# A change to a kernel

A Trainium2 kernel in Tile. Each change is traced through the code before it is run; then its result is given, and at the end why.

## The inputs

From the reference program:

~~~python
D_MODEL = 2048
BATCH = 1
SEQ = 512
DEPTH = 1
CHUNK = 64
Q_BLOCK = 128
D_SSM = D_MODEL // 2
SSD_HEADDIM = 64
SSD_HEADS = D_SSM // SSD_HEADDIM
SSD_GROUPS = 2
SSD_STATE = 128
SSD_CONV = 4
SSD_CONV_DIM = D_SSM + 2 * SSD_GROUPS * SSD_STATE
MLA_V = 128
MLA_HEADS = (D_MODEL - D_SSM) // MLA_V
MLA_NOPE = 128
MLA_ROPE = 64
MLA_Q_RANK = 512
MLA_KV_RANK = 256
ROPE_THETA = 10000.0
D_IN_PROJ = D_SSM + SSD_CONV_DIM + SSD_HEADS + MLA_Q_RANK + MLA_KV_RANK + MLA_ROPE
D_FF = 5632
FFN_CONV = 3
PLE_DIM = 256
NORM_EPS = 1e-6
kernel_name = "hybrid_ssd_mla_convffn_ple_block"
~~~

The reference program's inputs, by name, type and shape:

~~~text
x: float32 [1, 512, 2048]
p: float32 [1, 1, 512, 256]
positions: int32 [1, 512]
mix_norm_w: float32 [1, 2048]
w_in: float32 [1, 2048, 3408]
conv_w: float32 [1, 4, 1536]
conv_b: float32 [1, 1536]
dt_bias: float32 [1, 16]
a_log: float32 [1, 16]
d_skip: float32 [1, 16]
ssd_norm_w: float32 [1, 1024]
q_a_norm_w: float32 [1, 512]
w_q_b: float32 [1, 512, 1536]
kv_a_norm_w: float32 [1, 256]
w_kv_b: float32 [1, 256, 2048]
w_out: float32 [1, 2048, 2048]
ffn_norm_w: float32 [1, 2048]
w_ffn_up: float32 [1, 2048, 11264]
ffn_conv_w: float32 [1, 3, 11264]
ffn_conv_b: float32 [1, 11264]
w_ffn_down: float32 [1, 5632, 2048]
ple_norm_w: float32 [1, 2048]
w_ple_gate: float32 [1, 2048, 2048]
b_ple_gate: float32 [1, 2048]
w_ple_proj: float32 [1, 256, 2048]
ple_post_norm_w: float32 [1, 2048]
final_norm_w: float32 [2048]
~~~

## The kernel

This version passes the check below. Parts that the changes do not touch are left out, as marked.

~~~python
import math
from contextlib import ExitStack
import concourse.bass as bass
import concourse.tile as tile
from concourse import mybir
from concourse._compat import with_exitstack
F32 = mybir.dt.float32
F32R = mybir.dt.float32r
I32 = mybir.dt.int32
AF = mybir.ActivationFunctionType
ALU = mybir.AluOpType
AX = mybir.AxisListType
P = 128
S = 512
NT = S // P
DM = 2048
KT = DM // P
D_SSM = 1024
NH = 16
HD = 64
CH = 64
NST = 128
QR = 512
KVR = 256
MH = 8
NOPE = 128
ROPE = 64
VD = 128
DFF = 5632
PLE = 256
EPS = 1e-6
SCALE = 1.0 / math.sqrt(NOPE + ROPE)
BIG = 3.0e38
PI = 3.1415925
RND = 12582912.0
INV710 = 0.0014084508238220826
D710 = 6.0288706728107443e-05
INV2PI = 0.15915494309189535
C2A = 6.28125
C2B = 0.0019350051879882812
C2C = 3.019915981956753e-07
_LAYOUT = [
    ("ident", 128), ("mixg", 16), ("ones", 128), ("mhalf", 4),
    ("strict", 128), ("tri", 128), ("minmask", 128), ("freq", 1), ("sgn", 1),
    ("ffng", 16), ("pleg", 16), ("qag", 4), ("kvag", 2), ("ssdg", 8),
    ("convw", 48), ("convb", 12), ("dskip", 8), ("dtb", 1), ("alog", 1),
    ("fcw", 264), ("fcb", 88),
]
_OFF = {}
_o = 0
for _n, _w in _LAYOUT:
    _OFF[_n] = (_o, _w)
    _o += _w
NCONST = _o
NEARLY = 128 + 16 + 128 + 4
@with_exitstack
def block_kernel(ctx, tc, ins, out, dbg=None, stop=None):
    nc = tc.nc
    PS = bass.MemoryType.PSUM
    x, p, positions, consts = ins["x"], ins["p"], ins["positions"], ins["consts"]
    w_in, w_q_b, w_kv_b, w_out = ins["w_in"], ins["w_q_b"], ins["w_kv_b"], ins["w_out"]
    w_up, w_down = ins["w_ffn_up"], ins["w_ffn_down"]
    w_gate, w_proj = ins["w_ple_gate"], ins["w_ple_proj"]
    cpool = ctx.enter_context(tc.tile_pool(name="cpool", bufs=1))
    small = ctx.enter_context(tc.tile_pool(name="small", bufs=1))
    wpool = ctx.enter_context(tc.tile_pool(name="wpool", bufs=1))
    spool = ctx.enter_context(tc.tile_pool(name="spool", bufs=57))
    dpool = ctx.enter_context(tc.tile_pool(name="dpool", bufs=1, space=bass.MemoryType.DRAM))
    psum = ctx.enter_context(tc.tile_pool(name="psum", bufs=8, space=PS))
    cnt = [0]
    def nm(s):
        cnt[0] += 1
        return f"{s}_{cnt[0]}"
    def slot(name, dt=F32):
        return spool.tile([P, 512], dt, tag="s", name=nm(name))
    def bank(name):
        return psum.tile([P, 512], F32, tag="ps", name=nm(name))
    def tiny(name, w=4, bufs=6):
        return small.tile([P, w], F32, tag=f"t{w}_{bufs}", name=nm(name), bufs=bufs)
    def D(name, ap):
        if dbg is not None:
            dbg(nc, name, ap)
    cst = cpool.tile([P, NCONST], F32, name="cst")
    nc.scalar.dma_start(cst[:, :NEARLY], consts[:, :NEARLY])
    def C(name, a=0, b=None):
        o, w = _OFF[name]
        return cst[:, o + a:o + (w if b is None else b)]
    ident = C("ident")
    ones = C("ones")
    onesr = cpool.tile([P, P], F32R, name="onesr")
    nc.vector.tensor_copy(onesr, ones)
    def shaped(t, shape):
        if len(shape) == 2:
            return t[:, :shape[0] * shape[1]].rearrange("p (a b) -> p a b", a=shape[0])
        return t[:, :shape[0]]
    def wload(src, shape):
        raw = wpool.tile([P, 1024], F32, tag="raw", name=nm("raw"), bufs=3)
        v = shaped(raw, shape)
        nc.sync.dma_start(v, src)
        return v
    def wparts(shape):
        hi = wpool.tile([P, 1024], F32R, tag="hi", name=nm("whi"), bufs=3)
        lo = wpool.tile([P, 1024], F32R, tag="lo", name=nm("wlo"), bufs=3)
        return shaped(hi, shape), shaped(lo, shape)
    def wsplit(src, shape):
        raw = wload(src, shape)
        hi, lo = wparts(shape)
        nc.scalar.copy(hi, raw)
        nc.vector.tensor_tensor(lo, raw, hi.bitcast(F32), ALU.subtract)
        return hi, lo
    def wunit(w, k0, nk, c0, ncol):
        return wsplit(w[k0 * P:(k0 + nk) * P, c0:c0 + ncol].rearrange("(k p) c -> p k c", p=P),
                      (nk, ncol))
    class Stream:
        def __init__(self, specs):
            self.specs, self.i = specs, 0
            self.nxt = wunit(*specs[0])
        def get(self):
            cur = self.nxt
            self.i += 1
            self.nxt = wunit(*self.specs[self.i]) if self.i < len(self.specs) else None
            return cur
    def acc3(ps, a, b, first, last):
        nc.tensor.matmul(ps, a[0], b[0], start=first, stop=False)
        nc.tensor.matmul(ps, a[0], b[1], start=False, stop=False)
        nc.tensor.matmul(ps, a[1], b[0], start=False, stop=last)
    def cols(w, k, m):
        return w[0][:, k, m * P:(m + 1) * P], w[1][:, k, m * P:(m + 1) * P]
    def split(src, name, new=None):
        hi = (new or slot)(name + "h", F32R)
        lo = (new or slot)(name + "l", F32R)
        nc.scalar.copy(hi, src)
        nc.vector.tensor_tensor(lo, src, hi.bitcast(F32), ALU.subtract)
        return hi, lo
    def split_gain(src, g, name):
        hi = slot(name + "h", F32R)
        lo = slot(name + "l", F32R)
        nc.scalar.activation(hi, src, AF.Copy, scale=g)
        nc.vector.scalar_tensor_tensor(lo, src, g, hi.bitcast(F32), ALU.mult, ALU.subtract)
        return hi, lo
    class SumSq:
        def __init__(self, name):
            self.name, self.n, self.acc = name, 0, None
        def add(self, src):
            sq = slot(self.name + "sq")
            nc.scalar.activation(sq, src, AF.Square)
            if self.n == 0:
                self.acc = sq
            else:
                nc.gpsimd.tensor_tensor(self.acc, self.acc, sq, ALU.add)
            self.n += 1
        def tok(self, dim):
            ps = bank(self.name + "ss")
            for t in range(NT):
                nc.tensor.matmul(ps[:, t:t + 1], self.acc[:, t * P:(t + 1) * P], ones[:, 0:1],
                                 start=True, stop=True)
            ms = tiny("ms")
            nc.vector.tensor_scalar(ms, ps[:, :NT], 1.0 / dim, EPS, ALU.mult, ALU.add)
            self.rt = tiny("rt")
            nc.gpsimd.tensor_tensor(self.rt, ms, C("mhalf"), ALU.pow)
            return self.rt
        def diag(self):
            hi = small.tile([P, NT], F32R, tag="rth", name=nm("rth"), bufs=2)
            lo = tiny("rtl")
            nc.vector.tensor_copy(hi, self.rt)
            nc.vector.tensor_tensor(lo, self.rt, hi.bitcast(F32), ALU.subtract)
            self.dg = []
            for v in (hi.bitcast(F32), lo):
                d = slot("dg", F32R)
                nc.vector.tensor_tensor(d.rearrange("p (t q) -> p t q", t=NT),
                                        ident.unsqueeze(1).to_broadcast([P, NT, P]),
                                        v.unsqueeze(2).to_broadcast([P, NT, P]), ALU.mult)
                self.dg.append(d)
        def bcast(self):
            pb = bank(self.name + "bc")
            for i in range(2):
                nc.tensor.matmul(pb, onesr, self.dg[i], start=i == 0, stop=i == 1)
            rb = slot(self.name + "rb")
            nc.scalar.copy(rb, pb)
            return rb
    def drive(main, filler):
        debt = 0.0
        for wait in main:
            debt += wait
            while debt > 0.0 and filler is not None:
                d = next(filler, None)
                if d is None:
                    filler = None
                else:
                    debt -= d
    xd = dpool.tile([KT, P, S], F32, name="xd")
    ph1 = ctx.enter_context(ExitStack())
    ext = ph1.enter_context(tc.tile_pool(name="ext1", bufs=1))
    def eslot(name, dt=F32):
        return ext.tile([P, 512], dt, tag="e", name=nm(name), bufs=8)
    xg = []
    n0 = SumSq("n0")
    idle = slot("idle", mybir.dt.bfloat16)
    nc.vector.memset(idle, 0.0)
    nc.scalar.activation(slot("idle")[:, :8], idle[:, :8], AF.Copy, scale=0.0)
    pwarm = bank("warm")
    for _ in range(8):
        nc.tensor.matmul(pwarm, idle[:, :P], idle, start=True, stop=True)
    psA = [bank(f"pa{m}") for m in range(7)]
    wA = []
    xr = [None]
    def prep_x(kt):
        if kt == 0:
            xr[0] = shaped(wpool.tile([P, 1024], F32, tag="raw", name=nm("raw"), bufs=3), (NT, 256))
            for i in range(2):
                nc.sync.dma_start(xr[0][:, :, i * P:(i + 1) * P],
                                  x[:, i * P:(i + 1) * P].rearrange("(t p) f -> p t f", p=P))
        elif kt % 2 == 0:
            xr[0] = wload(x[:, kt * P:(kt + 2) * P].rearrange("(t p) f -> p t f", p=P), (NT, 256))
        pt = bank("xt")
        for t in range(NT):
            nc.tensor.transpose(pt[:, t * P:(t + 1) * P], xr[0][:, t, (kt % 2) * P:(kt % 2 + 1) * P], ident)
        xg.append(split_gain(pt, C("mixg", kt, kt + 1), "xg"))
        xt = slot("xt")
        nc.vector.tensor_copy(xt, pt)
        nc.gpsimd.dma_start(xd[kt], xt)
        n0.add(xt)
    def prep_w(kt):
        raw = wload(w_in[kt * P:(kt + 1) * P, 2560:3408], (848,))
        hi, lo = wparts((848,))
        for a, b, o in (((0, 256, 16), (256, 832, 16)) if kt == 0 else ((0, 832, 16),)) + ((832, 848, -832),):
            nc.scalar.copy(hi[:, a:b], raw[:, a + o:b + o])
            nc.vector.tensor_tensor(lo[:, a:b], raw[:, a + o:b + o], hi[:, a:b].bitcast(F32), ALU.subtract)
        wA.append((hi, lo))
    lead = 3
    nx = nw = 0
    for kt in range(KT):
        while nx < min(KT, kt + 1 + min(lead, kt + 1)):
            prep_x(nx)
            nx += 1
        while nw < min(KT, kt + 2):
            prep_w(nw)
            nw += 1
        if kt == 3:
            nc.sync.dma_start(cst[:, NEARLY:], consts[:, NEARLY:])
        if kt == KT - 1:
            n0.tok(DM)
            n0.diag()
        hi, lo = wA[kt]
        for m in range(7):
            if kt == KT - 1 and m == 5:
                rb0 = n0.bcast()
            c0, c1 = m * P, min(848, (m + 1) * P)
            acc3(psA[m][:c1 - c0], (hi[:, c0:c1], lo[:, c0:c1]), xg[kt], kt == 0, kt == KT - 1)
    order = [4, 5, 0, 1, 2, 3] + [-4, -3, -2, -1]
    st = Stream([(w_in, u * 4, 4, 1024 + g * 256, 256) for g in order for u in range(4)])
    nq, nk = SumSq("nq"), SumSq("nk")
    qa, kva = [], []
    for m in range(6):
        t = slot("qa")
        nc.vector.tensor_tensor(t, psA[m], rb0, ALU.mult)
        (qa if m < 4 else kva).append(t)
        (nq if m < 4 else nk).add(t)
    kd = slot("kd")
    nc.vector.tensor_tensor(kd[:80], psA[6][:80], rb0[:80], ALU.mult)
    D("qa", qa[0])
    D("kd", kd[:80])
    def softplus_dt():
# ... lines 264 to 268 left out
        ax = slot("ax")
        nc.vector.scalar_tensor_tensor(ax[:16], xb[:16], -1.0, xb[:16], ALU.mult, ALU.max)
        ex = slot("ex")
        nc.scalar.activation(ex[:16], ax[:16], AF.Exp, scale=-1.0)
        ea = tiny("ea", 1)
        nc.scalar.activation(ea[:16], C("alog")[:16], AF.Exp)
        den = slot("den")
# ... lines 276 to 283 left out
        nc.vector.scalar_tensor_tensor(pl[:16], pl[:16], 1.0, ex[:16], ALU.add, ALU.mult)
        nc.vector.tensor_scalar(xb[:16], xb[:16], 0.0, None, ALU.max)
        nc.vector.scalar_tensor_tensor(dta[:16], pl[:16], 2.0, xb[:16], ALU.mult, ALU.add)
        nc.vector.tensor_scalar(dta[32:48], dta[:16], ea[:16], -1.0, ALU.mult, ALU.mult)
# ... lines 288 to 290 left out
    xs = ext.tile([P, 8, S], F32, tag="big", name="xs", bufs=1)
# ... lines 292 to 294 left out
    def conv_x(j, ps):
        u = slot("u")
        nc.vector.tensor_tensor(u, ps, rb0, ALU.mult)
        o = slot("cv")
        cw = C("convw", j * 4, j * 4 + 4)
        nc.scalar.activation(o, u, AF.Identity, scale=cw[:, 3:4], bias=C("convb", j, j + 1))
        for d in (1, 2, 3):
            nc.vector.scalar_tensor_tensor(o[:, d:], u[:, :S - d], cw[:, 3 - d:4 - d], o[:, d:],
                                           ALU.mult, ALU.add)
        if j < 8:
            dst = xs[:, j]
        else:
            dst = slot("bc")
            bc[j - 8] = dst
        nc.scalar.activation(dst, o, AF.Silu)
        conv_done.add(j)
    def in_proj_rest():
        for g in order:
            ps = [bank("pd"), bank("pd")]
            for u in range(4):
                w = st.get()
                for m in range(2):
                    for k in range(4):
                        acc3(ps[m], cols(w, k, m), xg[u * 4 + k], u == 0 and k == 0, u == 3 and k == 3)
                if u == 3:
                    for m in range(2):
                        if g >= 0:
                            conv_x(g * 2 + m, ps[m])
                        else:
                            j = (g + 4) * 2 + m
                            zt[j] = slot("z")
                            nc.vector.tensor_tensor(zt[j], ps[m], rb0, ALU.mult)
                yield 5.2
    def rope_tables():
        posi = slot("posi", I32)
        nc.sync.dma_start(posi, positions[0:1, :].to_broadcast([P, S]))
        ang = slot("ang")
        nc.vector.tensor_copy(ang, posi)
        nc.vector.tensor_scalar(ang, ang, C("freq"), None, ALU.mult)
        q1 = slot("q1")
        nc.vector.tensor_scalar(q1, ang, INV710, RND, ALU.mult, ALU.add)
        nc.vector.tensor_scalar(q1, q1, RND, None, ALU.subtract)
        q1h = slot("q1h", F32R)
        nc.vector.tensor_copy(q1h, q1)
        q1l = slot("q1l")
        nc.vector.tensor_tensor(q1l, q1, q1h.bitcast(F32), ALU.subtract)
        nc.vector.scalar_tensor_tensor(ang, q1h.bitcast(F32), -710.0, ang, ALU.mult, ALU.add)
        nc.vector.scalar_tensor_tensor(ang, q1l, -710.0, ang, ALU.mult, ALU.add)
# ... lines 343 to 345 left out
        nc.vector.tensor_scalar(q3, q3, INV2PI, RND, ALU.mult, ALU.add)
        nc.vector.tensor_scalar(q3, q3, RND, None, ALU.subtract)
        for cc in (C2A, C2B, C2C):
            nc.vector.scalar_tensor_tensor(ang, q3, -cc, ang, ALU.mult, ALU.add)
# ... lines 350 to 353 left out
        nc.scalar.activation(cost, ang, AF.Sin, scale=0.5)
# ... lines 355 to 357 left out
        return sint, cost
    def rotate(dst, src, rows, co, si):
        tmp = slot("rt")
        for b0 in range(0, rows, 64):
            nc.vector.tensor_tensor(tmp[b0:b0 + 32], src[b0 + 32:b0 + 64], si[b0 + 32:b0 + 64], ALU.mult)
            nc.vector.tensor_tensor(tmp[b0 + 32:b0 + 64], src[b0:b0 + 32], si[b0:b0 + 32], ALU.mult)
        nc.vector.tensor_tensor(dst[:rows], src[:rows], co[:rows], ALU.mult)
        nc.vector.tensor_tensor(dst[:rows], dst[:rows], tmp[:rows], ALU.add)
    A = {}
# ... lines 367 to 389 left out
    def mla_split():
        A["kg"] = [split_gain(kva[j], C("kvag", j, j + 1), "kg") for j in range(2)]
        yield 0.0
        A["qg"] = [split_gain(qa[j], C("qag", j, j + 1), "qg") for j in range(4)]
        yield 3.0
# ... lines 395 to 400 left out
    dtt = small.tile([P, 4, 64], F32, name="dtt")
    cda = small.tile([P, 8, 16], F32, name="cda")
    dtt = small.tile([P, NT, 64], F32, name="dtt")
    cda = small.tile([P, NT, 16], F32, name="cda")
    adh = small.tile([P, NT, 16], F32R, name="adh")
    adl = small.tile([P, NT, 16], F32, name="adl")
    strictr = cpool.tile([P, P], F32R, name="strictr")
# ... lines 408 to 421 left out
    def h3(t, h=8):
        return t.rearrange("p (h d) -> p h d", h=h)
    def ssd_group(g):
        G = {}
# ... lines 426 to 428 left out
        def seg_a(q):
# ... lines 430 to 451 left out
            bt = v["bt"] = small.tile([P, P], F32, tag="bt", name=nm("bt"), bufs=2)
            nc.scalar.copy(bt, pb[:, :P])
            cbm = v["cbm"] = small.tile([P, P], F32, tag="cbm", name=nm("cbm"), bufs=2)
# ... lines 455 to 555 left out
    for _ in dense:
# ... lines 557 to 577 left out
    def mla_pair(hp):
# ... lines 579 to 635 left out
        def scores(i):
            rr = slice(i * 64, i * 64 + 64)
            for qb in range(NT):
                qs = slice(qb * P, (qb + 1) * P)
                n = (qb + 1) * P
                ps = bank("psc")
                if qb == 0:
                    nc.tensor.matmul(ps[:, :n], qf[i][:, qs], kf[i][:, :n], start=True, stop=False)
                    nc.tensor.matmul(ps[:, :n], qf[2][rr, qs], kr[rr, :n], start=False, stop=True)
                else:
                    acc3(ps[:, :n], (qn[i][0][:, qs], qn[i][1][:, qs]),
                         (kn[i][0][:, :n], kn[i][1][:, :n]), True, False)
                    nc.tensor.matmul(ps[:, :n], qst[i][:, qs], krh[:, :n], start=False, stop=False)
                    nc.tensor.matmul(ps[:, :n], qst[i][rr, qs], krl[rr, :n], start=False, stop=True)
                nc.vector.tensor_tensor(ps[:, qb * P:n], ps[:, qb * P:n], C("minmask"), ALU.min)
                mx = tiny("mx", 1, 8)
                nc.vector.reduce_max(mx, ps[:, :n], AX.X)
                nc.vector.tensor_scalar(mx, mx, -SCALE, None, ALU.mult)
                pr = slot("pr")
                sm = tiny("sm", 1, 8)
                nc.scalar.activation(pr[:, :n], ps[:, :n], AF.Exp, scale=SCALE, bias=mx, accum_out=sm)
                rs = tiny("rs", 1, 8)
                nc.vector.reciprocal(rs, sm)
                nc.vector.tensor_scalar(pr[:, :n], pr[:, :n], rs, None, ALU.mult)
                prob[i, qb] = pr
        pt_parts = {}
        def transposes(i):
            for kb in range(NT):
                pt = bank("pt")
                for qb in range(kb, NT):
                    nc.tensor.transpose(pt[:, qb * P:(qb + 1) * P], prob[i, qb][:, kb * P:(kb + 1) * P], ident)
                cs = slice(kb * P, S)
                if kb < 3:
                    ph, pl = slot("ph", F32R), slot("pl", F32R)
                    nc.scalar.copy(ph[:, cs], pt[:, cs])
                    nc.vector.tensor_tensor(pl[:, cs], pt[:, cs], ph[:, cs].bitcast(F32), ALU.subtract)
                    pt_parts[i, kb] = (ph, pl)
                else:
                    pf = small.tile([P, P], F32, tag="pf", name=nm("pf"), bufs=2)
                    nc.scalar.copy(pf, pt[:, cs])
                    pt_parts[i, kb] = pf
        def values(i):
            pv = bank("po")
            hc = slice(i * P, (i + 1) * P)
            for kb in range(NT):
                cs = slice(kb * P, S)
                pp = pt_parts[i, kb]
                if kb < 3:
                    acc3(pv[:, cs], (vp[kb][0][:, hc], vp[kb][1][:, hc]), (pp[0][:, cs], pp[1][:, cs]),
                         kb == 0, False)
                else:
                    nc.tensor.matmul(pv[:, cs], vp[kb][:, hc], pp, start=False, stop=True)
            j = hp * 2 + i
            if j == 0:
                ym[0] = ext.tile([P, 8, S], F32R, tag="big", name="ymh", bufs=1)
            hi, lo = ym[0][:, j], slot("ymlo", F32R)
            nc.scalar.copy(hi, pv)
            nc.vector.tensor_tensor(lo, pv, hi.bitcast(F32), ALU.subtract)
            y_parts[8 + j] = (hi, lo)
        scores(0)
        yield 5.0
        scores(1)
        yield 2.0
        transposes(0)
        yield 4.0 if hp else 10.0
        values(0)
        transposes(1)
        yield 6.0
        values(1)
    xT = [None] * KT
    def w_out_gen(half, st, done):
        for cu in range(8):
            ps = [bank("pw"), bank("pw")]
            for u in range(2):
                w = st.get()
                for m in range(2):
                    for k in range(4):
                        acc3(ps[m], cols(w, k, m), y_parts[half * 8 + u * 4 + k], u == 0 and k == 0,
                             u == 1 and k == 3)
                if u == 1:
                    for m in range(2):
                        j = cu * 2 + m
                        if xT[j] is None:
                            xT[j] = slot("xT")
                            nc.sync.dma_start(xT[j], xd[j])
                        nc.vector.tensor_tensor(xT[j], ps[m], xT[j], ALU.add)
                        done(j)
                yield 5.2
    def w_out_specs(half):
        return [(w_out, half * 8 + u * 4, 4, cu * 256, 256) for cu in range(8) for u in range(2)]
    pnd = dpool.tile([NT, 4, P, 512], F32, name="pnd")
    prs = small.tile([P, NT], F32, name="prs")
    def proj_gen():
        praw = wload(p.rearrange("(t p) f -> p t f", p=P), (NT, 256))
        pp = []
        for k in range(2):
            pt = bank("ppt")
            for t in range(NT):
                nc.tensor.transpose(pt[:, t * P:(t + 1) * P], praw[:, t, k * P:(k + 1) * P], ident)
            pp.append(split(pt, "pT"))
        yield 1.7
        pss = small.tile([P, NT, 4], F32, name="pss")
        for nb in range(4):
            w = wunit(w_proj, 0, 2, nb * 512, 512)
            for t in range(NT):
                ts = slice(t * P, (t + 1) * P)
                ps = bank("pp")
                for k in range(2):
                    acc3(ps, (pp[k][0][:, ts], pp[k][1][:, ts]), (w[0][:, k], w[1][:, k]), k == 0, k == 1)
                pr = slot("prj")
                nc.scalar.copy(pr, ps)
                nc.gpsimd.dma_start(pnd[t, nb], pr)
                nc.scalar.activation(pr, ps, AF.Square, accum_out=pss[:, t, nb:nb + 1])
            yield 5.2
        ms = tiny("ms")
        nc.vector.reduce_sum(ms, pss, AX.X)
        nc.vector.tensor_scalar(ms, ms, 1.0 / DM, EPS, ALU.mult, ALU.add)
        nc.gpsimd.tensor_tensor(prs, ms, C("mhalf"), ALU.pow)
    def chain(*gens):
        for g in gens:
            yield from g
    def mla():
        for hp in range(4):
            yield from mla_pair(hp)
    main = mla()
    gn = gate_norm(1)
    next(gn)
    next(main)
    next(gn)
    next(main)
    next(gn)
    fill = chain(w_out_gen(0, Stream(w_out_specs(0)), lambda j: None), proj_gen())
    drive(main, fill)
    for _ in fill:
        pass
    n1 = SumSq("n1")
    xg = [None] * KT
    def renorm(j, gname, nsum):
        xg[j] = split_gain(xT[j], C(gname, j, j + 1), "xg")
        nsum.add(xT[j])
    NCK = DFF // 512
    def up_specs(c):
        return [(w_up, u * 4, 4, part * DFF + c * 512 + h * 256, 256)
                for h in range(2) for part in range(2) for u in range(4)]
    def down_specs(c):
        return [(w_down, c * 4, 4, cu * 256, 256) for cu in range(8)]
    specs = w_out_specs(1) + up_specs(0)
    for c in range(NCK):
        specs += (up_specs(c + 1) if c + 1 < NCK else []) + down_specs(c)
    specs += [(w_gate, u * 2, 2, nb * 512, 512) for nb in range(4) for u in range(8)]
    st = Stream(specs)
    for _ in w_out_gen(1, st, lambda j: renorm(j, "ffng", n1)):
        pass
    D("x1", xT[5])
    ph1.close()
    ph2 = ctx.enter_context(ExitStack())
    ext2 = ph2.enter_context(tc.tile_pool(name="ext2", bufs=1))
    def fslot(name, dt=F32):
        return ext2.tile([P, 512], dt, tag="f", name=nm(name), bufs=16)
    rbf = [None]
    def ffn_conv(t, ps):
        u = fslot("u")
        nc.vector.tensor_tensor(u, ps, rbf[0], ALU.mult)
        o = fslot("o")
        cw = C("fcw", t * 3, t * 3 + 3)
        nc.scalar.activation(o, u, AF.Identity, scale=cw[:, 2:3], bias=C("fcb", t, t + 1))
        for d in (1, 2):
            nc.vector.scalar_tensor_tensor(o[:, d:], u[:, :S - d], cw[:, 2 - d:3 - d], o[:, d:],
                                           ALU.mult, ALU.add)
        return o
    def ffn_up(c):
        gp = []
        for h in range(2):
            pss = []
            for part in range(2):
                ps = [bank("pu"), bank("pu")]
                for u in range(4):
                    w = st.get()
                    for m in range(2):
                        for k in range(4):
                            acc3(ps[m], cols(w, k, m), xg[u * 4 + k], u == 0 and k == 0, u == 3 and k == 3)
                    if c == 0 and h == 0 and part == 1:
                        if u == 0:
                            n1.tok(DM)
                            n1.diag()
                        elif u == 1:
                            rbf[0] = n1.bcast()
                pss.append(ps)
            for m in range(2):
                t = c * 4 + h * 2 + m
                a = ffn_conv(t, pss[0][m])
                b = ffn_conv(44 + t, pss[1][m])
                nc.scalar.activation(a, a, AF.Silu)
                nc.vector.tensor_tensor(a, a, b, ALU.mult)
                gp.append(split(a, "g"))
                if t == 0:
                    D("g0", a)
        return gp
    n2 = SumSq("n2")
    def ffn_down(c, gp, last):
        for cu in range(8):
            w = st.get()
            for m in range(2):
                j = cu * 2 + m
                ps = bank("pn")
                for k in range(4):
                    acc3(ps, cols(w, k, m), gp[k], k == 0, k == 3)
                nc.vector.tensor_tensor(xT[j], ps, xT[j], ALU.add)
                if last:
                    renorm(j, "pleg", n2)
    gp = ffn_up(0)
    for c in range(NCK):
        gn = ffn_up(c + 1) if c + 1 < NCK else None
        ffn_down(c, gp, c == NCK - 1)
        gp = gn
    D("x2", xT[5])
    ph2.close()
    ext3 = ctx.enter_context(tc.tile_pool(name="ext3", bufs=1))
    bcs = []
    for name in ("ple_post_norm_w", "b_ple_gate", "final_norm_w"):
        b = ext3.tile([P, DM], F32, name=name)
        nc.sync.dma_start(b, ins[name][0:1, :].to_broadcast([P, DM]))
        bcs.append(b)
    pwb, bgb, fwb = bcs
    fss = small.tile([P, NT, 4], F32, name="fss")
    fms = small.tile([P, NT], F32, name="fms")
    xk, pn = {}, {}
    def x_back(nb, t):
        px = bank("pxt")
        for j in range(4):
            nc.tensor.transpose(px[:, j * P:(j + 1) * P], xT[nb * 4 + j][:, t * P:(t + 1) * P], ident)
        xk[t, nb] = slot("xk")
        nc.scalar.copy(xk[t, nb], px)
    def embed(nb, t):
        cs = slice(nb * 512, (nb + 1) * 512)
        pn[t, nb] = slot("pn")
        nc.sync.dma_start(pn[t, nb], pnd[t, nb])
        nc.vector.scalar_tensor_tensor(pn[t, nb], pn[t, nb], prs[:, t:t + 1], pwb[:, cs], ALU.mult, ALU.mult)
    rt2 = [None]
    gts = {}
    def gate_a(t, nb, ps):
        gt = gts[t, nb] = ext3.tile([P, 512], F32, tag="gt", name=nm("gt"), bufs=4)
        nc.vector.scalar_tensor_tensor(gt, ps, rt2[0][:, t:t + 1], bgb[:, nb * 512:(nb + 1) * 512],
                                       ALU.mult, ALU.add)
        nc.scalar.activation(gt, gt, AF.Sigmoid)
    def gate_b(t, nb):
        cs = slice(nb * 512, (nb + 1) * 512)
        gt, o = gts[t, nb], pn[t, nb]
        nc.vector.tensor_tensor(o, gt, o, ALU.mult)
        nc.vector.tensor_tensor(o, xk[t, nb], o, ALU.add)
        nc.scalar.activation(gt, o, AF.Square, accum_out=fss[:, t, nb:nb + 1])
        if nb < 3:
            nc.gpsimd.tensor_tensor(o, o, fwb[:, cs], ALU.mult)
        if nb == 2:
            nc.vector.reduce_sum(fms[:, t:t + 1], fss[:, t, :3], AX.X)
            nc.vector.tensor_scalar(fms[:, t:t + 1], fms[:, t:t + 1], 1.0 / DM, EPS, ALU.mult, ALU.add)
    frs = {}
    def final_a(t):
        ms = tiny("fm", 1, 4)
        nc.vector.tensor_scalar(ms, fss[:, t, 3:4], 1.0 / DM, fms[:, t:t + 1], ALU.mult, ALU.add)
        frs[t] = tiny("fr", 1, 4)
        nc.gpsimd.tensor_tensor(frs[t], ms, C("mhalf", 0, 1), ALU.pow)
    def final_b(t, nb):
        cs = slice(nb * 512, (nb + 1) * 512)
        o, fr = pn[t, nb], frs[t]
        if nb == 3:
            nc.vector.scalar_tensor_tensor(o, o, fr, fwb[:, cs], ALU.mult, ALU.mult)
        elif nb == 2 and t == NT - 1:
            nc.vector.tensor_scalar(o, o, fr, None, ALU.mult)
        else:
            nc.scalar.activation(o, o, AF.Copy, scale=fr)
        (nc.scalar if nb == 1 and t == NT - 1 else nc.sync).dma_start(out[t * P:(t + 1) * P, cs], o)
    def gate_mm(ps, t, w, kt):
        ts = slice(t * P, (t + 1) * P)
        acc3(ps, (xg[kt][0][:, ts], xg[kt][1][:, ts]), (w[0][:, kt % 2], w[1][:, kt % 2]),
             kt == 0, kt == KT - 1)
    for nb in range(4):
        ps = [bank("pg") for _ in range(NT)]
        late = 3 if nb == 3 else 0
        for u in range(8 - late):
            w = st.get()
            for k in range(2):
                for t in range(NT):
                    gate_mm(ps[t], t, w, u * 2 + k)
            if nb == 0 and u >= 1 and u <= 4:
                for t in range(NT):
                    x_back(u - 1, t)
            if nb == 0 and u == 5:
                rt2[0] = n2.tok(DM)
            if u == 4:
                for t in range(NT):
                    embed(nb, t)
        if late:
            ws = [st.get() for _ in range(late)]
            with tc.manual_schedule():
                for t in range(NT):
                    for i, w in enumerate(ws):
# ... lines 933 to 942 left out
                for i in (2, 0, 1, 3):
                    final_b(NT - 1, i)
        else:
            for t in range(NT):
                gate_a(t, nb, ps[t])
            for t in range(NT):
                gate_b(t, nb)
_INV_FREQ = [
# ... lines 951 to 959 left out
_W = ["w_in", "w_q_b", "w_kv_b", "w_out", "w_ffn_up", "w_ffn_down", "w_ple_gate", "w_ple_proj"]
def _arrays(inputs):
# ... lines 962 to 964 left out
    def cols(v):
        return v.reshape(-1, P).T
    def pad(v):
        o = np.zeros((P, v.shape[1]), f)
        o[:v.shape[0]] = v
        return o
    i, j = np.arange(P)[:, None], np.arange(P)[None, :]
    fr = np.array(_INV_FREQ, f)
    parts = {
        "ident": np.eye(P, dtype=f),
        "ones": np.ones((P, P), f),
        "mhalf": np.full((P, 4), -0.5, f),
        "strict": (i > j).astype(f),
        "tri": (i <= j).astype(f),
        "minmask": np.where((i < CH) & (j >= CH), -BIG, BIG).astype(f),
        "freq": np.tile(fr, 4)[:, None],
        "sgn": np.where((np.arange(P) % 64) < 32, 1.0, -1.0).astype(f)[:, None],
        "mixg": cols(a["mix_norm_w"]), "ffng": cols(a["ffn_norm_w"]), "pleg": cols(a["ple_norm_w"]),
        "qag": cols(a["q_a_norm_w"]), "kvag": cols(a["kv_a_norm_w"]), "ssdg": cols(a["ssd_norm_w"]),
        "convw": a["conv_w"].reshape(4, 12, P).transpose(2, 1, 0).reshape(P, 48),
        "convb": cols(a["conv_b"]),
        "dskip": np.repeat(a["d_skip"].reshape(8, 2), HD, axis=1).T,
        "dtb": pad(a["dt_bias"].reshape(16, 1)), "alog": pad(a["a_log"].reshape(16, 1)),
        "fcw": a["ffn_conv_w"].reshape(3, 88, P).transpose(2, 1, 0).reshape(P, 264),
        "fcb": cols(a["ffn_conv_b"]),
    }
    d = {"consts": np.ascontiguousarray(np.concatenate([parts[n] for n, _ in _LAYOUT], axis=1))}
    d["x"] = a["x"].reshape(S, DM)
    d["p"] = a["p"].reshape(S, PLE)
# ... lines 994 to 1000 left out
def kernel(**inputs):
# ... lines 1002 to 1008 left out
    for name, a in _arrays(inputs).items():
        arrays[f"in_{name}_dram"] = a
        aps[name] = nc.dram_tensor(f"in_{name}_dram", a.shape, _mybir.dt.from_np(a.dtype),
                                   kind="ExternalInput").ap()
    out = nc.dram_tensor("out_0_dram", (S, DM), F32, kind="ExternalOutput").ap()
# ... lines 1014 to 1018 left out
~~~

## The check

Each version is built for the chip and then run in the instruction-level simulator with its race detector on. The run must end, and the outputs must be finite and agree with the reference within bounds. A version can fail by a data race, a semaphore race, a deadlock, NaN or inf, wrong values, a read of memory that it has not written, or a refusal by the build. The simulator fills memory that was never written with NaN and refuses most reads of bytes that still belong to an earlier tile. Tile gives a tile its slot at its first write; tiles of one tag take their slots in the order in which the code first writes them, while other ready work may be reordered; a deadlock over slots is found when the kernel is built. The race detector takes semaphore waits and drains, with what follows from them, as order. Queue order serves between TensorE's matmuls and transposes, except in the row-tile case below; on another engine it does not order a compute instruction's write after an earlier compute instruction's read, whatever the distance. It also counts as data races, when nothing orders them, two engines on one PSUM bank and 32-partition quadrant, reads included; two matmuls from different row tiles of one tiling mode into one bank and quadrant; and two Pool instructions in which different Q7 cores both read or both write the same 16 partitions, the cores being counted from each operand's start partition. A wait on an engine's compute instruction covers its earlier compute instructions. Most reads of SBUF or PSUM bytes last written under another tensor's name are refused, padding included.

## Change 1, to the kernel above

~~~diff
--- before.py
+++ after.py
@@ -6,6 +6,8 @@
 from concourse._compat import with_exitstack
 F32 = mybir.dt.float32
 F32R = mybir.dt.float32r
+F16 = mybir.dt.float16
+BF16 = mybir.dt.bfloat16
 I32 = mybir.dt.int32
 AF = mybir.ActivationFunctionType
 ALU = mybir.AluOpType
@@ -31,6 +33,8 @@
 EPS = 1e-6
 SCALE = 1.0 / math.sqrt(NOPE + ROPE)
 BIG = 3.0e38
+EXPO = 0x7F800000
+XMAX = 45.26
 PI = 3.1415925
 RND = 12582912.0
 INV710 = 0.0014084508238220826
@@ -71,8 +75,8 @@
     def nm(s):
         cnt[0] += 1
         return f"{s}_{cnt[0]}"
-    def slot(name, dt=F32):
-        return spool.tile([P, 512], dt, tag="s", name=nm(name))
+    def slot(name, dt=F32, shape=(512,)):
+        return spool.tile([P, *shape], dt, tag="s", name=nm(name))
     def bank(name):
         return psum.tile([P, 512], F32, tag="ps", name=nm(name))
     def tiny(name, w=4, bufs=6):
@@ -94,13 +98,13 @@
             return t[:, :shape[0] * shape[1]].rearrange("p (a b) -> p a b", a=shape[0])
         return t[:, :shape[0]]
     def wload(src, shape):
-        raw = wpool.tile([P, 1024], F32, tag="raw", name=nm("raw"), bufs=3)
+        raw = wpool.tile([P, 1024], F32, tag="raw", name=nm("raw"), bufs=6)
         v = shaped(raw, shape)
         nc.sync.dma_start(v, src)
         return v
     def wparts(shape):
         hi = wpool.tile([P, 1024], F32R, tag="hi", name=nm("whi"), bufs=3)
-        lo = wpool.tile([P, 1024], F32R, tag="lo", name=nm("wlo"), bufs=3)
+        lo = wpool.tile([P, 1024], F32R, tag="lo", name=nm("wlo"), bufs=2)
         return shaped(hi, shape), shaped(lo, shape)
     def wsplit(src, shape):
         raw = wload(src, shape)
@@ -178,6 +182,32 @@
             rb = slot(self.name + "rb")
             nc.scalar.copy(rb, pb)
             return rb
+    onesb = cpool.tile([P, P], BF16, name="onesb")
+    nc.vector.memset(onesb, 1.0)
+    junk = cpool.tile([P, 1024], BF16, name="junk")
+    def scale_sum(st16):
+        tot = bank("tot")[:, :1]
+        nc.tensor.matmul(tot, onesb, st16, start=True, stop=True)
+        return tot
+    def scale_of(tot, f):
+        t = small.tile([P, 1], F32, tag="sct", name=nm("sct"), bufs=4)
+        p = small.tile([P, 1], F32, tag="scp", name=nm("scp"), bufs=12)
+        q = small.tile([P, 1], F32, tag="scq", name=nm("scq"), bufs=8)
+        nc.vector.tensor_scalar(t, tot, f, 1e-30, ALU.mult, ALU.max)
+        nc.vector.tensor_scalar(p.bitcast(I32), t.bitcast(I32), EXPO, None, ALU.bitwise_and)
+        nc.vector.tensor_scalar(q.bitcast(I32), t.bitcast(I32), EXPO, EXPO, ALU.bitwise_and, ALU.bitwise_xor)
+        return p, q
+    def stat16(st):
+        s16 = small.tile([P, 1], BF16, tag="st16", name=nm("st16"), bufs=4)
+        with nc.allow_low_precision("a bound, used for a power of two"):
+            nc.vector.reduce_sum(s16, st, AX.X)
+        return s16
+    def pair16(src, q, new=None):
+        w = src.shape[1]
+        t = slot("h16", F16, (2, 512))
+        nc.scalar.activation(t[:, 0], src, AF.Copy, scale=q)
+        nc.vector.scalar_tensor_tensor(t[:, 1], src, q, t[:, 0], ALU.mult, ALU.subtract)
+        return t[:, 0], t[:, 1]
     def drive(main, filler):
         debt = 0.0
         for wait in main:
@@ -206,7 +236,7 @@
     xr = [None]
     def prep_x(kt):
         if kt == 0:
-            xr[0] = shaped(wpool.tile([P, 1024], F32, tag="raw", name=nm("raw"), bufs=3), (NT, 256))
+            xr[0] = shaped(wpool.tile([P, 1024], F32, tag="raw", name=nm("raw"), bufs=6), (NT, 256))
             for i in range(2):
                 nc.sync.dma_start(xr[0][:, :, i * P:(i + 1) * P],
                                   x[:, i * P:(i + 1) * P].rearrange("(t p) f -> p t f", p=P))
@@ -774,17 +804,77 @@
         xg[j] = split_gain(xT[j], C(gname, j, j + 1), "xg")
         nsum.add(xT[j])
     NCK = DFF // 512
+    class Scaled:
+        AHEAD = 6
+        def __init__(self, specs):
+            self.specs, self.loaded, self.done = specs, 0, 0
+            self.raw, self.parts, self.st, self.p, self.q = {}, {}, {}, {}, {}
+        def load(self, upto):
+            while self.loaded < min(upto, len(self.specs)):
+                i = self.loaded
+                w, k0, nk, c0, ncol = self.specs[i]
+                r = self.raw[i] = wpool.tile([P, 1024], F32, tag="raw", name=nm("raw"), bufs=6)
+                nc.sync.dma_start(shaped(r, (nk, ncol)),
+                                  w[k0 * P:(k0 + nk) * P, c0:c0 + ncol].rearrange("(k p) c -> p k c", p=P))
+                g = i // 4
+                if i % 4 == 0:
+                    self.st[g] = small.tile([P, 4], F32, tag="wst", name=nm("wst"), bufs=3)
+                nc.scalar.activation(junk, r, AF.Abs, accum_out=self.st[g][:, i % 4:i % 4 + 1])
+                if i % 4 == 3:
+                    self.st[g] = stat16(self.st[g])
+                self.loaded += 1
+        def scale(self, g):
+            if g in self.st and g not in self.p and self.loaded >= 4 * g + 4:
+                self.p[g], self.q[g] = scale_of(scale_sum(self.st.pop(g)), 2.0 ** -13)
+        def split(self, i):
+            if i in self.raw and i // 4 in self.q:
+                r, q = self.raw.pop(i), self.q[i // 4]
+                t = wpool.tile([P, 2, 1024], F16, tag="hi", name=nm("w16"), bufs=3)
+                nc.scalar.activation(t[:, 0], r, AF.Copy, scale=q)
+                nc.vector.scalar_tensor_tensor(t[:, 1], r, q, t[:, 0], ALU.mult, ALU.subtract)
+                self.parts[i] = t
+        def start(self):
+            for i in range(self.AHEAD - 1):
+                self.load(i + 1)
+                if i == 4:
+                    self.scale(0)
+                yield
+            self.split(0)
+            yield
+        def step(self, ncol):
+            i = self.done
+            self.split(i + 1)
+            self.load(i + 1 + self.AHEAD)
+            t = self.parts.pop(i).rearrange("p s (k c) -> p s k c", c=ncol)
+            return (t[:, 0], t[:, 1]), i // 4
+        def after(self):
+            i = self.done
+            if i % 4 == 2:
+                self.scale(i // 4 + 1)
+            self.done += 1
     def up_specs(c):
         return [(w_up, u * 4, 4, part * DFF + c * 512 + h * 256, 256)
                 for h in range(2) for part in range(2) for u in range(4)]
     def down_specs(c):
         return [(w_down, c * 4, 4, cu * 256, 256) for cu in range(8)]
-    specs = w_out_specs(1) + up_specs(0)
+    fspecs = up_specs(0)
     for c in range(NCK):
-        specs += (up_specs(c + 1) if c + 1 < NCK else []) + down_specs(c)
-    specs += [(w_gate, u * 2, 2, nb * 512, 512) for nb in range(4) for u in range(8)]
-    st = Stream(specs)
-    for _ in w_out_gen(1, st, lambda j: renorm(j, "ffng", n1)):
+        fspecs += (up_specs(c + 1) if c + 1 < NCK else []) + down_specs(c)
+    fw = Scaled(fspecs)
+    gst = tiny("gst", 1, 1)
+    nc.vector.tensor_reduce(gst, C("ffng"), AX.X, ALU.max, apply_absolute_value=True)
+    gp, gq = scale_of(scale_sum(stat16(gst)), XMAX * 2.0 ** -13)
+    gs = small.tile([P, KT], F32, name="gs")
+    nc.vector.tensor_scalar(gs, C("ffng"), gq, None, ALU.mult)
+    cup = small.tile([P, 1], F32, name="cup")
+    nc.vector.tensor_scalar(cup, gp, 0.25, None, ALU.mult)
+    ahead = fw.start()
+    n = 0
+    for _ in w_out_gen(1, Stream(w_out_specs(1)), lambda j: n1.add(xT[j])):
+        n += 1
+        if n >= 10:
+            next(ahead, None)
+    for _ in ahead:
         pass
     D("x1", xT[5])
     ph1.close()
@@ -792,62 +882,76 @@
     ext2 = ph2.enter_context(tc.tile_pool(name="ext2", bufs=1))
     def fslot(name, dt=F32):
         return ext2.tile([P, 512], dt, tag="f", name=nm(name), bufs=16)
-    rbf = [None]
-    def ffn_conv(t, ps):
-        u = fslot("u")
-        nc.vector.tensor_tensor(u, ps, rbf[0], ALU.mult)
+    n1.tok(DM)
+    n1.diag()
+    rb1 = n1.bcast()
+    for j in range(KT):
+        t = fslot("xn")
+        nc.vector.scalar_tensor_tensor(t, xT[j], gs[:, j:j + 1], rb1, ALU.mult, ALU.mult)
+        h = slot("x16", F16, (2, 512))
+        nc.scalar.copy(h[:, 0], t)
+        nc.vector.tensor_tensor(h[:, 1], t, h[:, 0], ALU.subtract)
+        xg[j] = (h[:, 0], h[:, 1])
+    def ffn_conv(t, ps, taps):
         o = fslot("o")
-        cw = C("fcw", t * 3, t * 3 + 3)
-        nc.scalar.activation(o, u, AF.Identity, scale=cw[:, 2:3], bias=C("fcb", t, t + 1))
+        nc.scalar.activation(o, ps, AF.Identity, scale=taps[:, 2:3], bias=C("fcb", t, t + 1))
         for d in (1, 2):
-            nc.vector.scalar_tensor_tensor(o[:, d:], u[:, :S - d], cw[:, 2 - d:3 - d], o[:, d:],
+            nc.vector.scalar_tensor_tensor(o[:, d:], ps[:, :S - d], taps[:, 2 - d:3 - d], o[:, d:],
                                            ALU.mult, ALU.add)
         return o
     def ffn_up(c):
-        gp = []
+        gv, gst = [], small.tile([P, 4], F32, tag="gst", name=nm("gst"), bufs=2)
         for h in range(2):
-            pss = []
+            oo = []
             for part in range(2):
                 ps = [bank("pu"), bank("pu")]
                 for u in range(4):
-                    w = st.get()
+                    w, g = fw.step(256)
                     for m in range(2):
                         for k in range(4):
                             acc3(ps[m], cols(w, k, m), xg[u * 4 + k], u == 0 and k == 0, u == 3 and k == 3)
-                    if c == 0 and h == 0 and part == 1:
-                        if u == 0:
-                            n1.tok(DM)
-                            n1.diag()
-                        elif u == 1:
-                            rbf[0] = n1.bcast()
-                pss.append(ps)
+                    fw.after()
+                taps = small.tile([P, 6], F32, tag="taps", name=nm("taps"), bufs=3)
+                t = part * 44 + c * 4 + h * 2
+                nc.vector.tensor_scalar(taps, C("fcw", t * 3, t * 3 + 6), fw.p[g], cup, ALU.mult, ALU.mult)
+                oo.append([ffn_conv(t + m, ps[m], taps[:, m * 3:m * 3 + 3]) for m in range(2)])
             for m in range(2):
-                t = c * 4 + h * 2 + m
-                a = ffn_conv(t, pss[0][m])
-                b = ffn_conv(44 + t, pss[1][m])
+                a, b = oo[0][m], oo[1][m]
                 nc.scalar.activation(a, a, AF.Silu)
                 nc.vector.tensor_tensor(a, a, b, ALU.mult)
-                gp.append(split(a, "g"))
-                if t == 0:
+                i = h * 2 + m
+                nc.scalar.activation(junk[:, :512], a, AF.Abs, accum_out=gst[:, i:i + 1])
+                gv.append(a)
+                if c == 0 and i == 0:
                     D("g0", a)
-        return gp
+        return gv, stat16(gst)
+    def ffn_gate(gv, s16):
+        p, q = scale_of(scale_sum(s16), 2.0 ** -13)
+        return [pair16(a, q) for a in gv], p
     n2 = SumSq("n2")
-    def ffn_down(c, gp, last):
+    def ffn_down(c, gp, pg, last):
+        inv = None
         for cu in range(8):
-            w = st.get()
+            w, g = fw.step(256)
+            if cu % 4 == 0:
+                inv = small.tile([P, 1], F32, tag="inv", name=nm("inv"), bufs=3)
+                nc.vector.tensor_scalar(inv, fw.p[g], pg, 0.25, ALU.mult, ALU.mult)
             for m in range(2):
                 j = cu * 2 + m
                 ps = bank("pn")
                 for k in range(4):
                     acc3(ps, cols(w, k, m), gp[k], k == 0, k == 3)
-                nc.vector.tensor_tensor(xT[j], ps, xT[j], ALU.add)
+                nc.vector.scalar_tensor_tensor(xT[j], ps, inv, xT[j], ALU.mult, ALU.add)
                 if last:
                     renorm(j, "pleg", n2)
-    gp = ffn_up(0)
+            fw.after()
+    cur = ffn_gate(*ffn_up(0))
     for c in range(NCK):
-        gn = ffn_up(c + 1) if c + 1 < NCK else None
-        ffn_down(c, gp, c == NCK - 1)
-        gp = gn
+        nxt = ffn_up(c + 1) if c + 1 < NCK else None
+        if c == NCK - 1:
+            st = Stream([(w_gate, u * 2, 2, nb * 512, 512) for nb in range(4) for u in range(8)])
+        ffn_down(c, *cur, c == NCK - 1)
+        cur = ffn_gate(*nxt) if nxt else None
     D("x2", xT[5])
     ph2.close()
     ext3 = ctx.enter_context(tc.tile_pool(name="ext3", bufs=1))
~~~

### Trace

1. The diff, hunk by hunk.
 - New constants F16, BF16, EXPO, XMAX.
 - `slot` takes a shape; `(2, 512)` in F16 is 2048 bytes, as before, tag `s`.
 - Tag `raw` goes from 3 to 6 slots, in `wload` and `prep_x`. Tag `lo` goes from 3 to 2. Tag `hi` stays at 3.
 - New `onesb`, `junk`, `scale_sum` (a PSUM bank), `scale_of` (tags sct 4, scp 12, scq 8), `stat16` (st16 4), `pair16`.
 - New `Scaled` loader over `raw` and `hi`; `Stream(w_out_specs(1))` alone before it; scales from `ffng`; `start()` from trip 10.
 - `ffn_up`, `ffn_gate`, `ffn_down` use scaled fp16 pairs; `ffn_conv` reads PSUM directly; a new `Stream` for `w_gate` is made before the last `ffn_down`.
 - The gate loop with `late` and `manual_schedule` is unchanged.

2. Space. `spool` 57*2048 = 116736. `wpool` 24576 + 12288 + 8192 = 45056. The largest ext pool is 32768 in each phase: 16384 + 16384, then 16*2048, then 3*8192 + 4*2048. `cst` has 1130 columns, 4520 bytes; `onesr` and `strictr` 1024; `onesb` and `junk` 2304. That sums to 202408 of about 212,800. Lines around the `small` pool's tiles are left out (in `seg_a` and others), so the total cannot be confirmed; its printed tiles are about 7 KiB. This stays a residual risk.

3. Are the new operands legal? `scale_sum` multiplies bf16 by bf16 into one PSUM column, `start=True`. `scale_of` reads `tot` from PSUM as the only tensor input and writes `t` in SBUF; the bitwise ops run on I32 views at both ends. XOR after AND turns exponent e into 255-e, so p*q = 2^(255-254) = 2. A group therefore carries a factor of 2 in p*q, so 1/(q_w*q_x) = p_w*p_x/4, and `cup` and `inv` both carry 0.25. The scales agree. `stat16` sits inside `allow_low_precision`. The Pool engine never gets a PSUM operand. `ffn_conv` has one PSUM input and one SBUF input per VectorE op. These close.

4. Are all bytes written before they are read? In `load`, column i%4 of `wst` is written by each of four activations before `stat16` at i%4 == 3. `gst[:, i]` is written for i = 0..3 before `stat16(gst)`. A raw tile is `[P, 1024]`, and both spec shapes (4*256) fill it. `C("ffng")` arrived with the late constants DMA. `x16` and `h16` halves are both written. Closed.

5. `raw` occupancy. `w_out_gen` yields 16 times; n = 10..14 load units 0..4, and `scale(0)` follows at the fifth. At trip 15 `Stream` loads its last unit: five held plus one is 6 of 6, and that one is freed by its own split. n = 15 does `split(0)`. `step` at i = 0: split(1), load 5 and 6; held 2..6, five. Middle, i = 100: split(101), load 106; held 102..106, five. Before the last `ffn_down`, done = 256 and loaded = 262; held 257..261, five, and the `w_gate` raw is the sixth and is released by its split. Closed.

6. Is q[g] there when `split` asks? `after` at i%4 == 2 calls `scale(i//4+1)`. At i = 2, loaded = 9 >= 8; `step(3)` then splits unit 4 with q[1]. At i = 258, loaded = 264 covers group 65. Closed.

7. `hi` occupancy. In `Scaled`, units i and i+1. During the last `ffn_down`, the first `w_gate` hi adds one: 3 of 3, and unit i is freed by matmuls already written. Closed.

8. `s` slots at the end: xT 16, the pleg pairs 32, gp 4, n2's acc and one or two squares, about 54 of 57. The `x16` tiles end with the last `ffn_up`. `f` slots: 8 outputs per chunk, 4 of them kept; 16 suffice.

9. `lo` with 2 slots: where are more than two live? `prep_w` writes unit kt+1 before the matmuls of kt; unit kt-1 is already consumed, so two live. `Stream.get` in ordinary loops: cur and nxt, two. `mla_weights` and `mla_prep` are left out, so they are not judged.

10. The gate's tail is printed: `late = 3 if nb == 3 else 0`, then `ws = [st.get() for _ in range(late)]`. Specs number 32. Gets before it: 3*8 + 5 = 29, consuming 0..28, and unit 29 was split by the 29th get. First late get: cur = 29, `wunit` for 30. Second: cur = 30, `wunit` for 31. Third: cur = 31, nxt None. So units 29, 30 and 31 all have `lo` tiles written before the first matmul of the manual schedule.

11. Slots for these. lo[29] and lo[30] take the two slots once 27 and 28 are released by their matmuls. lo[31] is first written by `nc.vector.tensor_tensor(lo, raw, ...)` and needs one of 29 or 30 released. Their readers are in `for t in range(NT): for i, w in enumerate(ws):`, t outside, units inside. Lines 933 to 942 are left out, yet `gate_mm` passes `w[1]` to `acc3`, and the sum must take units 29..31 for every t. lo[29]'s last read is at t = 3, after unit 31's matmuls at t = 0. Those matmuls need lo[31].

12. Could another order free it? Tiles of one tag are first written in code order, and the block is manually scheduled with unit 31's use at t = 0 ahead of unit 29's at t = 3. lo[31] waits for lo[29] or lo[30], each waiting for matmuls behind lo[31]'s reader. With three slots each unit had its own; `hi` at 3 still does, and `raw` is ample. The cycle is over slots of tag `lo`.

13. Weighing. The arithmetic, scales, raw and hi counts hold up. An unseen `small` total could refuse the build, but nothing printed shows it. The slot cycle on `lo` in the last gate column block is there on every schedule and should be found while the kernel is built. The forecast is a deadlock.

Verdict before the run: it deadlocks (chance of passing: 4 in 100).

### Result

The version deadlocked.

~~~text
DeadlockException: Deadlock detected!
Tile wlo_2948_17164 (needed by I-17166, InstTensorTensor from kernel.py::113) is waiting for a slot of tag 'lo' of pool 'wpool' (bufs=2); all of that tag's slots are held by wlo_2938_17116, wlo_2945_17158.
If the tiles on a line above must be live at the same time, raise bufs= for their tag or give some of them another tag.
  line 1118, in kernel: with _tile.TileContext(nc) as tc:
~~~

## Trying a fix

Steps 10 to 12 found this. The message's InstTensorTensor from line 113 is the third late `lo` write, wlo_2948_17164; wlo_2938_17116 and wlo_2945_17158 hold both slots. Three are needed; taking one slot from `raw`, with `AHEAD` reduced, pays for it.

~~~diff
--- before.py
+++ after.py
@@ -99,5 +99,5 @@
         return t[:, :shape[0]]
     def wload(src, shape):
-        raw = wpool.tile([P, 1024], F32, tag="raw", name=nm("raw"), bufs=6)
+        raw = wpool.tile([P, 1024], F32, tag="raw", name=nm("raw"), bufs=5)
         v = shaped(raw, shape)
         nc.sync.dma_start(v, src)
@@ -105,5 +105,5 @@
     def wparts(shape):
         hi = wpool.tile([P, 1024], F32R, tag="hi", name=nm("whi"), bufs=3)
-        lo = wpool.tile([P, 1024], F32R, tag="lo", name=nm("wlo"), bufs=2)
+        lo = wpool.tile([P, 1024], F32R, tag="lo", name=nm("wlo"), bufs=3)
         return shaped(hi, shape), shaped(lo, shape)
     def wsplit(src, shape):
@@ -237,5 +237,5 @@
     def prep_x(kt):
         if kt == 0:
-            xr[0] = shaped(wpool.tile([P, 1024], F32, tag="raw", name=nm("raw"), bufs=6), (NT, 256))
+            xr[0] = shaped(wpool.tile([P, 1024], F32, tag="raw", name=nm("raw"), bufs=5), (NT, 256))
             for i in range(2):
                 nc.sync.dma_start(xr[0][:, :, i * P:(i + 1) * P],
@@ -806,5 +806,5 @@
     NCK = DFF // 512
     class Scaled:
-        AHEAD = 6
+        AHEAD = 5
         def __init__(self, specs):
             self.specs, self.loaded, self.done = specs, 0, 0
@@ -814,5 +814,5 @@
                 i = self.loaded
                 w, k0, nk, c0, ncol = self.specs[i]
-                r = self.raw[i] = wpool.tile([P, 1024], F32, tag="raw", name=nm("raw"), bufs=6)
+                r = self.raw[i] = wpool.tile([P, 1024], F32, tag="raw", name=nm("raw"), bufs=5)
                 nc.sync.dma_start(shaped(r, (nk, ncol)),
                                   w[k0 * P:(k0 + nk) * P, c0:c0 + ncol].rearrange("(k p) c -> p k c", p=P))
@@ -837,5 +837,5 @@
             for i in range(self.AHEAD - 1):
                 self.load(i + 1)
-                if i == 4:
+                if i == 3:
                     self.scale(0)
                 yield
~~~

Units 29, 30 and 31 each get a `lo` slot, and `wpool` stays at 45056 bytes. `Scaled` holds four raws, leaving one for `Stream`. At i = 2, loaded is 8, just enough for `scale(1)`; at i = 258 it is 264. `start` scales group 0 after its fourth load. The unseen `small` total and faults hidden behind the deadlock remain, but the unchanged space total favours a pass. Chance of passing: 85 in 100.

The patched version passed the check.

The run confirms that three `lo` slots with five `raw` slots build and pass, though no patched version ran on a chip. The patch cures the fault. It gives up one unit of the loader's look-ahead and keeps the scaled fp16 pairs. `AHEAD`, `raw` and the test `i == 3` were tested together with `lo`, so none is proven alone. The pass shows that the `small` tiles fit the unchanged space total.

## Why change 1 failed

The deciding rule is that a slot returns only after the last use of its tile. With it go the rule that a tile takes its slot at its first write, and the order of `for t in range(NT)` around `enumerate(ws)`, under `tc.manual_schedule()`. That order puts unit 31's use at t = 0 ahead of the last uses of units 29 and 30. The `gate_mm` calls inside the loops are left out. In the kernel before change 1, `lo` had `bufs=3` at the same late block, one slot for each late unit.

On a chip. The build stops while the instructions are being ordered, so no program exists and nothing reaches a chip.

The trace in hindsight. The forecast was right, for the right cause, and steps 10 to 12 decided it. Recounted, the 264 specs, the printed sum of 202408 bytes and p*q = 2 hold. Steps 11 and 12 rested partly on left-out lines for the `gate_mm` calls; the message and the passing run bear them out. Step 9 left `mla_weights` and `mla_prep` open, and the message names only the late gate tile. Step 2 left the `small` total open; the patched version keeps the same space total and passes, so that total fits. Six `raw` slots sufficed, but with `AHEAD = 5` the same accounting closes at five, which paid for the third `lo` slot.

To carry over. When a change lowers `bufs` on a shared tag, find the places where several of its tiles are live at once, such as `[st.get() for _ in range(late)]`, and count them, including any that the stream prefetches. Then check whether the last use of a tile holding a slot must come after a use of the tile that waits for one.
